# A change to a kernel

A Trainium2 kernel in raw Bass. Each change is traced through the code before it is run; then its result is given, and at the end why.

## The inputs

From the reference program:

~~~python
D_MODEL = 2048
BATCH = 1
SEQ = 256
DEPTH = 2
EXPAND = 2
W_MIX = EXPAND * D_MODEL
W_CONV = W_MIX // 2
CONV_GROUPS = 16
CONV_WIDTH = 3
N_RET_HEADS = 8
W_RET = W_MIX - W_CONV
RET_DV = W_RET // N_RET_HEADS
RET_DK = RET_DV // 2
W_QK = N_RET_HEADS * RET_DK
RET_CHUNK = 128
ROPE_THETA = 10000.0
NORM_EPS = 1e-6
W_IN_SPLITS = (W_CONV, W_CONV, W_CONV, W_CONV, W_QK, W_QK, W_RET, W_RET)
W_IN_TOTAL = sum(W_IN_SPLITS)
kernel_name = "hybrid_shortconv_retention_parallel_heads"
_drawn_inputs = setup_inputs
def setup_inputs(seed: int = 0) -> dict:
    key = jax.random.key(seed)
    ks = jax.random.split(key, 12)
    f32 = jnp.float32
    x = jax.random.normal(ks[0], (BATCH, SEQ, D_MODEL), f32)
    c = jax.random.normal(ks[1], (BATCH, D_MODEL), f32)
    offset = jax.random.randint(ks[2], (BATCH, 1), 0, 1024, dtype=jnp.int32)
    positions = jnp.arange(SEQ, dtype=jnp.int32)[None, :] + offset
    norm_pre = 1.0 + 0.05 * jax.random.normal(ks[3], (DEPTH, D_MODEL), f32)
    norm_post = 1.0 + 0.05 * jax.random.normal(ks[4], (DEPTH, D_MODEL), f32)
    w_ada = 0.1 * D_MODEL ** -0.5 * jax.random.normal(ks[5], (DEPTH, D_MODEL, 3 * D_MODEL), f32)
    b_ada = 0.01 * jax.random.normal(ks[6], (DEPTH, 3 * D_MODEL), f32)
    w_in = D_MODEL ** -0.5 * jax.random.normal(ks[7], (DEPTH, D_MODEL, W_IN_TOTAL), f32)
    conv_w = CONV_WIDTH ** -0.5 * jax.random.normal(ks[8], (DEPTH, CONV_WIDTH, W_CONV), f32)
    gn_gain = 1.0 + 0.05 * jax.random.normal(ks[9], (DEPTH, W_RET), f32)
    w_out = W_MIX ** -0.5 * jax.random.normal(ks[10], (DEPTH, W_MIX, D_MODEL), f32)
    return {"x": x, "c": c, "positions": positions, "norm_pre": norm_pre, "norm_post": norm_post,
            "w_ada": w_ada, "b_ada": b_ada, "w_in": w_in, "conv_w": conv_w,
            "gn_gain": gn_gain, "w_out": w_out}
def setup_inputs(seed=0):
    import zlib
    import numpy as np
    out = dict(_drawn_inputs(seed))
    spreads = {}
    factors = {'norm_pre': 6.423, 'norm_post': 8.0, 'b_ada': 3.971, 'gn_gain': 200.0}
    for name, (base, spread) in spreads.items():
        noise = np.random.default_rng([zlib.crc32(name.encode()), seed]).standard_normal(out[name].shape)
        drawn = base * np.exp(spread * noise) if base else spread * noise
        out[name] = __import__('jax').numpy.asarray(drawn.astype(out[name].dtype))
    for name, factor in factors.items():
        out[name] = (out[name] * factor).astype(out[name].dtype)
    return out
~~~

## The kernel

This version passes the check below. Parts that the changes do not touch are left out, as marked.

~~~python
import math
from contextlib import ExitStack
import numpy as np
import concourse.bass as bass
from concourse import mybir
F32 = mybir.dt.float32
F32R = mybir.dt.float32r
I32 = mybir.dt.int32
ALU = mybir.AluOpType
ACT = mybir.ActivationFunctionType
P = 128
D = 2048
S = 256
LAYERS = 2
KT = D // P
NT = S // P
W_CONV = 2048
HEADS = 8
DK, DV = 128, 256
W_QK = HEADS * DK
CONV_K = 3
EPS = 1e-6
COL_GB, COL_GC, COL_U, COL_G = 0, W_CONV, 2 * W_CONV, 3 * W_CONV
COL_Q = 4 * W_CONV
COL_V = COL_Q + 2 * W_QK
COL_GR = COL_V + HEADS * DV
BLK = 512
TILES = BLK // P
CK = 4
GROUPS = KT // CK
SLOTS = 4
QK, VV, GC, UU, GB, GG, GR = range(7)
BLOCKS = 7
TURNS = 4
CH_TURN = BLOCKS * GROUPS
CH_OUT = (2 * D // (CK * P)) * (D // BLK)
OUT_CH = 2 * D // (CK * P)
CH_LAYER = TURNS * CH_TURN + CH_OUT
POOL_G = 3
SQUARE_ORDER = (0, 1, 3, 2)
LEAD = 4
COL = 32
ADA_START = 8
ADA_TURN = (3, 1)
Z_TURN = 26
Z_OUT = D // P
Z_LAYER = TURNS * Z_TURN + Z_OUT
LO_TURN = 24
LO_LAYER = TURNS * LO_TURN + Z_OUT
PRM_B, PRM_PRE, PRM_POST, PRM_GN, PRM_C, PRM_CW = 0, 96, 128, 160, 192, 208
PRM = 304
def ada_before(layer):
    n = ADA_TURN[layer] * GROUPS
    at = [0] * (CH_TURN + LEAD)
    for i in range(n):
        at[LEAD + 1 + (i * (CH_TURN - LEAD)) // n] += 1
    return at
def mod_points(layer):
    return (GC, GB, GR) if layer == 0 else (GR,)
def build(nc, x, c, positions, norm_pre, norm_post, w_ada, b_ada, w_in, conv_w, gn_gain, w_out,
          consts, decay, out):
    ctx = ExitStack()
    with ctx:
        def sb(name, shape, dt=F32):
            return ctx.enter_context(nc.sbuf_tensor(name, shape, dt))
        def sem(name):
            return ctx.enter_context(nc.semaphore(name))
        xT = sb("xT", [P, KT, S])
        H = sb("H", [P, KT, 2 * S], F32R)
        Y2 = sb("Y2", [P, KT, 2 * S], F32R)
        yr = sb("yr", [P, KT, S])
        stage = sb("stage", [P, SLOTS, CK, BLK])
# ... lines 73 to 76 left out
        bufC = sb("bufC", [P, 4, S])
        cu = sb("cu", [P, 4, S + 2])
        v_sb = sb("v_sb", [P, NT, 2 * DV])
        sg = sb("sg", [P, 4, S])
        p_sb = sb("p_sb", [P, 2, 3 * P])
        lo_sb = sb("lo_sb", [P, 2, S])
        dec = sb("dec", [P, 2, S])
        cos_t = sb("cos_t", [P, S])
        sin_t = sb("sin_t", [P, S])
        acc = sb("acc", [P, BLK])
# ... lines 87 to 94 left out
        c_cols = sb("c_cols", [P, KT, COL])
# ... lines 96 to 105 left out
        Z = [ctx.enter_context(nc.psum_tensor(f"Z{t}", [P, 2 * S], F32)) for t in range(4)]
        SC = [ctx.enter_context(nc.psum_tensor(f"SC{t}", [P, 2 * S], F32)) for t in range(2)]
        IN = [ctx.enter_context(nc.psum_tensor(f"IN{t}", [P, 2 * S], F32)) for t in range(2)]
        s_par = sem("params_loaded")
        s_x = sem("x_loaded")
        s_pos = sem("positions_loaded")
        s_dec = sem("decay_loaded")
        s_stage = [sem(f"stage_loaded{i}") for i in range(SLOTS)]
        s_k = [sem(f"k_columns_loaded{i}") for i in range(GROUPS)]
        s_used = sem("stage_used")
# ... lines 116 to 119 left out
        s_z = sem("z_free")
        s_swap = sem("qk_swapped")
        s_rope = sem("rope_done")
        s_sgr = sem("silu_gr_done")
        s_sc = sem("scores_done")
        s_p = sem("p_done")
        s_in = sem("inner_done")
        s_mv = sem("head_stats_done")
        s_rs = sem("head_rstd_done")
        s_yn = sem("heads_normalised")
        s_tr = sem("heads_transposed")
        s_yr = sem("yret_done")
# ... lines 132 to 139 left out
        s_acc = sem("ada_acc_done")
# ... lines 141 to 156 left out
        s_adapart = sem("ada_chunk_multiplied")
# ... lines 158 to 176 left out
        s_held = {e: sem(f"{e}_held") for e in ("sp", "dve", "pool")}
        block = ctx.enter_context(nc.Block())
        def hold(eng, name):
            eng.sem_inc(s_held[name], 1)
        class Steps:
            def __init__(self, eng, s):
                self.eng, self.s, self.n, self.turn, self.per = eng, s, 0, None, 0
            def then(self, ins):
                ins.then_inc(self.s, 1)
                self.n += 1
                self.last = self.n if self.turn is None else self.n + self.turn * self.per
            def wait(self):
                self.eng.wait_ge(self.s, self.last)
            def loop(self, turn, per):
                self.turn, self.per, self.at = turn, per, self.n
            def end(self, turns):
                assert self.n - self.at == self.per, (self.n - self.at, self.per)
                self.n += self.per * (turns - 1)
                self.turn = None
        def stage_pos(layer, j, w):
            base = ADA_START * GROUPS
            for earlier in range(layer):
                base += TURNS * (CH_TURN + ADA_TURN[earlier] * GROUPS) + CH_OUT
            return base + w + sum(ada_before(layer)[:w + 1]) + j * (CH_TURN + ADA_TURN[layer] * GROUPS)
        def out_pos(layer, nb, w):
            return stage_pos(layer, TURNS, 0) + OUT_CH * nb + w
        def ck(layer, j, w):
            return CH_LAYER * layer + w + j * CH_TURN
        def ck_out(layer, nb, w):
            return CH_LAYER * layer + TURNS * CH_TURN + w + nb * OUT_CH
        def z_at(layer, j, b):
            return 4 + Z_LAYER * layer + 4 * b - (2 if b > VV else 0) + j * Z_TURN
        def zlo_at(layer, j, b):
            return LO_LAYER * layer + 4 * b - (4 if b > VV else 0) + j * LO_TURN
        def z_out(layer, nb):
            return 4 + Z_LAYER * layer + TURNS * Z_TURN + nb * 4
        def zlo_out(layer, nb):
            return LO_LAYER * layer + TURNS * LO_TURN + nb * 4
        def ada_no(layer, j, m):
            return ADA_START + (TURNS * ADA_TURN[0] if layer else 0) + m + j * ADA_TURN[layer]
        def ada_bank(b):
            return SC[1] if b == GC else IN[1]
        def out_banks(g):
            return (Z[0:2], Z[2:4], SC, Z[0:2])[g]
        ADA_WHAT = (((0, 2), (1, 1), (1, 0)), ((1, 2),))
        @block.sync
        def _(sp):
            def load(slot, pos, dst, src, first=False):
                if not first:
                    sp.wait_ge(s_used, pos - SLOTS + 1)
                    hold(sp, "sp")
                sp.dma_start(dst, src).then_inc(s_stage[slot], 16)
            def rows(w, kc):
                return w[kc * CK * P:(kc + 1) * CK * P, :].rearrange("(a p) n -> p a n", p=P)
            sp.dma_start(ident[:, :], consts).then_inc(s_par, 16)
            pr = yr[:, :, :].rearrange("p t s -> p (t s)")
            for l in range(LAYERS):
# ... lines 234 to 239 left out
                sp.dma_start(bufA[48 * l:48 * l + 48, 2, 0:P],
                             conv_w[l, :, :].rearrange("k (r q) -> (k r) q", q=P)).then_inc(s_par, 16)
            sp.dma_start(bufA[96:112, 1, 0:P], c[0, :].rearrange("(r q) -> r q", q=P)).then_inc(s_par, 16)
            pos = 0
            for g in range(GROUPS):
                for part in (1, 0):
                    for kc in range(GROUPS):
                        col = part * D + g * BLK
                        if pos >= SLOTS:
                            sp.wait_ge(s_adapart, pos - SLOTS + 1)
                        load(pos % SLOTS, pos, stage[:, pos % SLOTS, :, :],
                             rows(w_ada[0, :, :], kc)[:, :, col:col + BLK], first=True)
                        if pos == SLOTS - 1:
                            for i in range(NT):
                                sp.dma_start(pr[:, i * D:(i + 1) * D], x[0, i * P:(i + 1) * P, :]).then_inc(s_x, 16)
                        pos += 1
            sp.wait_ge(s_adapart, GROUPS * ADA_START)
            sp.dma_start(dec[:, :, :], decay[0, :, :, :]).then_inc(s_dec, 16)
            for l in range(LAYERS):
                before = ada_before(l)
                with sp.Fori(0, TURNS) as j:
                    slot0 = stage_pos(l, 0, 0) % SLOTS
                    assert slot0 == 0
                    ada = 0
                    for w in range(CH_TURN):
                        for i in range(before[w]):
                            al, part = ADA_WHAT[l][ada // GROUPS]
                            rel = stage_pos(l, 0, w) - before[w] + i
                            p = stage_pos(l, j, w) - before[w] + i
                            load(rel % SLOTS, p, stage[:, rel % SLOTS, :, :],
                                 rows(w_ada[al, :, :], ada % GROUPS)[:, :, bass.ds(j * BLK + part * D, BLK)])
                            ada += 1
                        rel, p = stage_pos(l, 0, w), stage_pos(l, j, w)
                        b, kc = divmod(w, GROUPS)
                        dst = stage[:, rel % SLOTS, :, :]
                        src = rows(w_in[l, :, :], kc)
                        if b == QK:
                            sp.wait_ge(s_used, p - SLOTS + 1)
                            hold(sp, "sp")
                            sp.dma_start(dst[:, :, 0:2 * DK], src[:, :, bass.ds(j * 2 * DK + COL_Q, 2 * DK)])\
                                .then_inc(s_stage[rel % SLOTS], 16)
                            sp.dma_start(dst[:, :, 2 * DK:], src[:, :, bass.ds(j * 2 * DK + COL_Q + W_QK, 2 * DK)])\
                                .then_inc(s_k[kc], 16)
                        else:
                            col = {VV: COL_V, GR: COL_GR, GC: COL_GC, UU: COL_U, GB: COL_GB, GG: COL_G}[b]
                            load(rel % SLOTS, p, dst, src[:, :, bass.ds(j * BLK + col, BLK)])
                        if w == CH_TURN - 4:
                            sp.wait_ge(s_p, 2 * TURNS * l + 2 + 2 * j)
                            hold(sp, "sp")
                            sp.dma_start(dec[:, :, :], decay[bass.ds(j + 1, 1), :, :, :]
                                         .rearrange("o p h s -> p (o h) s")).then_inc(s_dec, 16)
                for kc in range(GROUPS):
                    sp.sem_inc(s_k[kc], 16)
                with sp.Fori(0, D // BLK) as nb:
# ... lines 294 to 296 left out
            for g in range(GROUPS):
                for i in range(NT):
                    sp.wait_ge(s_oc[i], g + 1)
                    sp.dma_start(out[0, i * P:(i + 1) * P, g * BLK:(g + 1) * BLK],
                                 stage[:, i, g, :]).then_inc(s_out, 16)
            sp.wait_ge(s_out, 16 * GROUPS * NT)
        @block.scalar
        def _(act):
            def split(slot, value, w, n, block=GROUPS):
                parity = w % 2
                act.wait_ge(s_stage[slot], value)
                for h in range(2):
                    act.wait_ge(s_pe, 4 * n + (4 if h or w % block == 1 else 2))
                    nc.scalar.copy(w_hi[:, 2 * parity + h, :, :],
                                   stage[:, slot, 2 * h:2 * h + 2, :]).then_inc(s_hi, 1)
            def z_low(pe, t, zlo, z):
                act.wait_ge(s_pe, pe)
                act.wait_ge(s_z, z)
                nc.scalar.copy(lo_sb[:, t % 2, :], Z[t][:, S:2 * S]).then_inc(s_zlo, 1)
            def ada_hi(k):
                act.wait_ge(s_acc, k + 1)
                act.wait_ge(s_mm, k)
                nc.scalar.copy(acc_hi[:, :], acc[:, :]).then_inc(s_ahi, 1)
            def x_squares(base, k):
                for i, g in enumerate(SQUARE_ORDER):
                    if k and g == POOL_G:
                        act.wait_ge(s_xp, k)
                    else:
                        act.wait_ge(s_xn, base + g + 1)
                    if i >= 2:
                        act.wait_ge(s_xsum, KT * k + 4 * (i - 1))
                    nc.scalar.activation((bufA, bufB)[i % 2][:, :, :], xT[:, 4 * g:4 * g + 4, :],
                                         ACT.Square).then_inc(s_xsq, 1)
            def h_hi(l, g):
                for t in range(4):
                    k = 4 * g + t
                    act.wait_ge(s_hf, KT * l + k + 1)
                    nc.scalar.activation(H[:, k, 0:S], (bufA, bufB)[g % 2][:, t, :], ACT.Identity,
                                         bias=mod[:, 48 * l + k:48 * l + k + 1]).then_inc(s_hhi, 1)
            act.dma_start(bufC[:, 0, :].bitcast(I32),
                          positions.rearrange("a s -> (a s)").partition_broadcast(P)).then_inc(s_pos, 16)
            act.wait_ge(s_tpc, 4)
            nc.scalar.activation(c_cols[:, :, 0], prm[:, PRM_C:PRM_C + KT], ACT.Silu).then_inc(s_cs, 1)
            nc.scalar.activation(c_silu[:, :], prm[:, PRM_C:PRM_C + KT], ACT.Silu).then_inc(s_cs, 1)
            for g in range(GROUPS):
                for i in range(2):
                    act.wait_ge(s_tp, 3 + 2 * g + i + 1)
                    nc.scalar.copy(xT[:, 4 * g + 2 * i:4 * g + 2 * i + 2, :],
                                   (SC, IN)[g % 2][i][:, :].rearrange("p (t s) -> p t s", t=2)).then_inc(s_xc, 1)
            act.wait_ge(s_xc, 2 * GROUPS)
            act.sem_inc(s_xn, GROUPS)
            def first_split(l, w):
                p = stage_pos(l, 0, w)
                act.wait_ge(s_k[w], 16 * ((TURNS + 1) * l + 1))
                split(p % SLOTS, 16 * (p // SLOTS + 1), w, ck(l, 0, w))
            x_squares(0, 0)
# ... lines 353 to 355 left out
            act.wait_ge(s_tab, 1)
            nc.scalar.activation(sin_t[:, :], bufC[:, 1, :], ACT.Sin).then_inc(s_sin, 1)
            nc.scalar.activation(cos_t[:, :], bufC[:, 1, :], ACT.Sin, scale=0.5).then_inc(s_sin, 1)
            for g in range(1, GROUPS):
                ada_hi(2 * g)
                ada_hi(2 * g + 1)
                if g == GROUPS - 1:
                    first_split(0, 0)
                h_hi(0, g)
            for l in range(LAYERS):
                before = ada_before(l)
                span = CH_TURN + ADA_TURN[l] * GROUPS
                if l:
                    for g in range(GROUPS):
                        h_hi(l, g)
                for w in range(1 if l == 0 else 2, LEAD):
                    first_split(l, w)
                with act.Fori(0, TURNS) as j:
                    seen = 0
                    for w in range(LEAD, CH_TURN + LEAD):
                        rel = stage_pos(l, 0, w)
                        if w >= CH_TURN:
                            act.wait_ge(s_k[w - CH_TURN], j * 16 + 16 * ((TURNS + 1) * l + 2))
                        split(rel % SLOTS, j * (16 * span // SLOTS) + 16 * (rel // SLOTS + 1), w, ck(l, j, w))
                        seen += before[w]
# ... lines 381 to 383 left out
                        if (b, w % GROUPS) == (GC, 3):
                            act.wait_ge(s_rs, TURNS * l + 1 + j)
                            for q in range(4):
                                ins = nc.scalar.activation(bufC[:, q, :], IN[q // 2][:, (q % 2) * DV:(q % 2 + 1) * DV],
                                                           ACT.Identity, bias=nb4[:, q:q + 1], scale=rs4[:, q:q + 1])
                            ins.then_inc(s_yn, 1)
                        if (b, w % GROUPS) == (GG, 3):
                            act.wait_ge(s_y, TURNS * l + 1 + j)
                            nc.scalar.copy(Y2[:, bass.ds(j * 4, 4), 0:S], bufC[:, :, :]).then_inc(s_yhi, 1)
                        if w % GROUPS:
                            continue
# ... lines 395 to 457 left out
        def _(dve):
            me = Steps(dve, s_vd)
            V = nc.vector
            def split(slot, parity, n, rest=None):
                for h in range(2):
                    dve.wait_ge(s_hi, 2 * n + h + 1)
                    ins = V.tensor_tensor(w_lo[:, 2 * parity + h, :, :], stage[:, slot, 2 * h:2 * h + 2, :],
                                          w_hi[:, 2 * parity + h, :, :].bitcast(F32), ALU.subtract)
                    ins.then_inc(s_lo, 1)
                if rest:
                    rest()
                dve.wait_ge(s_lo, 2 * n + 2)
                used(2 if rest else 1)
# ... lines 471 to 484 left out
            def ada_low(k):
                dve.wait_ge(s_ahi, k + 1)
                V.tensor_tensor(acc_lo[:, :], acc[:, :], acc_hi[:, :].bitcast(F32), ALU.subtract).then_inc(s_alo, 1)
            def used(count=1):
                dve.sem_inc(s_used, count)
            def mods(k, col, bank):
                dve.wait_ge(s_mm, k + 1)
                V.tensor_tensor(mod[:, bass.ds(col, 4)], ada_bank(bank)[:, 0:8:2], prm[:, bass.ds(col, 4)], ALU.add)\
                    .then_inc(s_mod, 1)
            def z_out_of(t, zlo, dst):
                dve.wait_ge(s_zlo, zlo)
                V.tensor_tensor(dst, Z[t][:, 0:S], lo_sb[:, t % 2, :], ALU.add).then_inc(s_z, 1)
            def rstd(k, bank):
                by_token = diag.rearrange("p (i q) -> p i q", i=NT)
                every = ident[:, 0:P].rearrange("p (o q) -> p o q", o=1).broadcast_to([P, NT, P])
                me.then(V.tensor_tensor(by_token, bank[:, 0:S].rearrange("p (i q) -> p i q", i=NT), every, ALU.mult))
                me.wait()
                me.then(V.tensor_reduce(var2[:, :], by_token, mybir.AxisListType.X, ALU.add))
                me.wait()
                me.then(V.tensor_scalar(var2[:, :], var2[:, :], 1.0 / D, EPS, ALU.mult, ALU.add))
                me.wait()
                dve.sem_inc(s_var, 1)
                dve.wait_ge(s_pow, k)
                for i in range(NT):
                    ins = V.tensor_scalar(diag[:, i * P:(i + 1) * P], ident[:, 0:P], rs2[:, i:i + 1], None, ALU.mult)
                ins.then_inc(s_diag, 1)
                dve.wait_ge(s_rt, k)
            def spread(bank):
                return bank[:, S:2 * S].rearrange("p (o s) -> p o s", o=1).broadcast_to([P, 4, S])
            def h_scale(l, g):
                gains = ga[:, 4 * g:4 * g + 4]
                me.then(V.scalar_tensor_tensor(gains, mod[:, 48 * l + KT + 4 * g:48 * l + KT + 4 * g + 4],
                                               1.0, prm[:, PRM_PRE + KT * l + 4 * g:PRM_PRE + KT * l + 4 * g + 4],
                                               ALU.add, ALU.mult))
                me.wait()
                for t in range(4):
                    k = 4 * g + t
                    V.scalar_tensor_tensor((bufA, bufB)[g % 2][:, t, :], xT[:, k, :], ga[:, k:k + 1], SC[0][:, S:2 * S],
                                           ALU.mult, ALU.mult).then_inc(s_hf, 1)
            def h_low(l, g):
                for t in range(4):
                    k = 4 * g + t
                    dve.wait_ge(s_hhi, KT * l + k + 1)
                    V.scalar_tensor_tensor(H[:, k, S:2 * S], (bufA, bufB)[g % 2][:, t, :], mod[:, 48 * l + k:48 * l + k + 1],
                                           H[:, k, 0:S].bitcast(F32), ALU.add, ALU.subtract).then_inc(s_h, 1)
# ... lines 530 to 546 left out
            for k in range(ADA_START):
                g, part = k // 2, 1 - k % 2
                dve.wait_ge(s_adapart, GROUPS * (k + 1))
                V.tensor_copy(acc[:, :], Z[2 + k % 2][:, :]).then_inc(s_acc, 1)
                ada_low(k)
                mods(k, KT * part + 4 * g, 1)
                if k == 1:
                    dve.wait_ge(s_xsum, KT)
                    rstd(1, SC[0])
                if k == ADA_START - 1:
                    split(stage_pos(0, 0, 0) % SLOTS, 0, ck(0, 0, 0))
                if part == 0:
                    dve.wait_ge(s_mod, k + 1)
                    h_scale(0, g)
                    h_low(0, g)
            for l in range(LAYERS):
                yhi0 = l * (TURNS + GROUPS)
                before = ada_before(l)
                span = CH_TURN + ADA_TURN[l] * GROUPS
                for w in range(1 if l == 0 else 2, LEAD):
                    split(stage_pos(l, 0, w) % SLOTS, w % 2, ck(l, 0, w))
                with dve.Fori(0, TURNS) as j:
                    me.loop(j, PER_TURN[l])
                    seen = 0
# ... lines 571 to 647 left out
                def out_block(nb, first=False, last=False):
                    for w in range(LEAD if first else 1, OUT_CH + (0 if last and l == LAYERS - 1 else 1)):
                        split(w % SLOTS, w % 2, ck_out(l, nb, w))
                        if first and w < LEAD + GROUPS:
                            q = 4 * (w - LEAD)
                            dve.wait_ge(s_yhi, yhi0 + TURNS + w - LEAD + 1)
                            V.tensor_tensor(H[:, q:q + 4, S:2 * S], yr[:, q:q + 4, :],
                                            H[:, q:q + 4, 0:S].bitcast(F32), ALU.subtract).then_inc(s_hr, 1)
                    for t in range(TILES):
                        z_out_of(t, zlo_out(l, nb) + t + 1,
                                 yr[:, bass.ds(nb * 4 + t, 1), :].rearrange("p o s -> p (o s)"))
# ... lines 659 to 687 left out
        def _(pool):
            me = Steps(pool, s_pd)
            G = nc.gpsimd
            def step(ins):
                me.then(ins)
                me.wait()
            def rstd(k):
                pool.wait_ge(s_var, k)
                G.tensor_tensor(rs2[:, :], var2[:, :], mhalf[:, 0:NT], ALU.pow).then_inc(s_pow, 1)
# ... lines 697 to 723 left out
            def all4(t):
                return t[:, :].rearrange("p (o s) -> p o s", o=1).broadcast_to([P, 4, S])
# ... lines 726 to 766 left out
        def _(pe):
            T = nc.tensor
            I = ident[:, 0:P]
            def order(tiles, last):
                if last:
                    return [(t, a) for t in range(tiles) for a in range(CK)]
                return [(t, 2 * h + a) for h in range(2) for t in range(tiles) for a in range(2)]
            def chunk(parity, n, kc, rhs, z, nk=GROUPS, h=None):
                for t, a in order(TILES, kc == nk - 1):
                    if kc == 0 and a == 0:
                        pe.wait_ge(s_z, z(t))
                    if t == 0 and a % 2 == 0:
                        pe.wait_ge(s_lo, 2 * n + a // 2 + 1)
                        if h is not None:
                            pe.wait_ge(s_h, h + CK * kc + a + 2)
                    wh = w_hi[:, 2 * parity + a // 2, a % 2, t * P:(t + 1) * P]
                    wl = w_lo[:, 2 * parity + a // 2, a % 2, t * P:(t + 1) * P]
                    act = rhs(CK * kc + a)
                    start = kc == 0 and a == 0
                    stop = kc == nk - 1 and a == CK - 1
                    if start:
                        T.matmul(Z[t][:, :], wh, act, start=True, stop=False)
                    ins = T.matmul(Z[t][:, 0:S], wl, act[:, 0:S], start=False, stop=False)
                    if not start:
                        ins = T.matmul(Z[t][:, :], wh, act, start=False, stop=stop)
                    if kc == nk - 1 and a == CK - 1:
                        ins.then_inc(s_pe, 1)
                    elif kc < nk - 1 and a % 2 and t == TILES - 1:
                        ins.then_inc(s_pe, 2)
            def v_chunk(parity, n, kc, z):
                for i, a in order(NT, kc == GROUPS - 1):
                    if kc == 0 and a == 0:
                        pe.wait_ge(s_z, z(i))
                    if i == 0 and a % 2 == 0:
                        pe.wait_ge(s_lo, 2 * n + a // 2 + 1)
                    wh = w_hi[:, 2 * parity + a // 2, a % 2, :]
                    wl = w_lo[:, 2 * parity + a // 2, a % 2, :]
                    hh = H[:, CK * kc + a, i * P:(i + 1) * P]
                    hl = H[:, CK * kc + a, S + i * P:S + (i + 1) * P]
                    T.matmul(Z[i][:, :], hh, wh, start=kc == 0 and a == 0, stop=False)
                    T.matmul(Z[i][:, :], hh, wl, start=False, stop=False)
                    ins = T.matmul(Z[i][:, :], hl, wh, start=False,
                                   stop=kc == GROUPS - 1 and a == CK - 1)
                    if kc == GROUPS - 1 and a == CK - 1:
                        ins.then_inc(s_pe, 2)
                    elif kc < GROUPS - 1 and a % 2 and i == NT - 1:
                        ins.then_inc(s_pe, 2)
            def ada_sum(k, b):
                pe.wait_ge(s_alo, k + 1)
                for t in range(TILES):
                    T.matmul(ada_bank(b)[:, 2 * t:2 * t + 2], acc_hi[:, t * P:(t + 1) * P], ones_r[:, :], start=True, stop=False)
                    ins = T.matmul(ada_bank(b)[:, 2 * t:2 * t + 2], acc_lo[:, t * P:(t + 1) * P], ones_r[:, :], start=False, stop=True)
                ins.then_inc(s_mm, 1)
            def spread(k, banks):
                pe.wait_ge(s_diag, k)
                for bank, done in zip(banks, (s_rt, s_rt2)):
                    T.matmul(bank[:, S:2 * S], ones[:, :], diag, start=True, stop=True).then_inc(done, 1)
            def keep_clock(n):
                for _ in range(n):
                    T.matmul(Z[0][:, 0:P], ones[:, :], ones[:, :], start=True, stop=True)
            def x_sum(k):
                for g in range(GROUPS):
                    pe.wait_ge(s_xsq, GROUPS * k + g + 1)
                    for t in range(4):
                        T.matmul(SC[0][:, 0:S], ones[:, :], (bufA, bufB)[g % 2][:, t, :], start=g == 0 and t == 0,
                                 stop=g == 3 and t == 3).then_inc(s_xsum, 1)
# ... lines 833 to 835 left out
            def x_transposes():
                pe.wait_ge(s_x, 32)
                rows = yr[:, :, :].rearrange("p t s -> p (t s)")
                for g in range(GROUPS):
# ... lines 840 to 845 left out
                                ins = T.transpose((SC, IN)[g % 2][i][:, q * S + tok * P:q * S + (tok + 1) * P],
                                                  rows[:, col:col + P], I)
                        ins.then_inc(s_tp, 1)
            pe.sem_inc(s_pe, 8)
            pe.wait_ge(s_tpc, 5)
            pe.wait_ge(s_cs, 2)
            for k in range(ADA_START):
                if k >= 2:
                    pe.wait_ge(s_acc, k - 1)
                for kc in range(GROUPS):
                    pe.wait_ge(s_stage[kc], 16 * (k + 1))
                    for a in range(CK):
                        ins = T.matmul(Z[2 + k % 2][COL * a:COL * (a + 1), :], c_cols[:, CK * kc + a, :], stage[:, kc, a, :],
                                       start=kc == 0, stop=kc == GROUPS - 1)
                    ins.then_inc(s_adapart, 1)
                    if (k, kc) == (3, 0):
                        spread(1, SC[:1])
# ... lines 863 to 867 left out
                    if k > 1:
                        pe.wait_ge(s_mod, k - 1)
                    ada_sum(k - 1, GR)
            pe.wait_ge(s_mod, ADA_START - 1)
            ada_sum(ADA_START - 1, GR)
            for l in range(LAYERS):
                with nc.Fori(0, TURNS, engines=(mybir.EngineType.PE,), hint_back_edge=True) as j:
                    for b in range(BLOCKS):
                        pb = b - 1 if b else GR
                        z0 = z_at(l, j, b) - (2 if pb == VV else 4)
                        for kc in range(GROUPS):
                            w = GROUPS * b + kc
                            z = lambda t: z0 + min(t + 1, 2 if pb == VV else 4)
                            if b == VV:
                                v_chunk(w % 2, ck(l, j, w), kc, z)
                            else:
                                chunk(w % 2, ck(l, j, w), kc, lambda k: H[:, k, :], z, h=KT * l if b == QK else None)
                        if b == VV:
                            pe.wait_ge(s_rope, TURNS * l + 1 + j)
                            pe.wait_ge(s_yr, 4 * TURNS * l + 4 + 4 * j)
                            for h in range(2):
                                q, k = bufC[:, h, :], bufC[:, 2 + h, :]
                                T.matmul(SC[h][:, 0:S], k[:, 0:P], q, start=True, stop=True)
                                T.matmul(SC[h][:, S:S + P], k[:, P:S], q[:, P:S], start=True, stop=True).then_inc(s_sc, 1)
                        if b == GC:
                            for h in range(2):
                                pe.wait_ge(s_p, 2 * TURNS * l + h + 1 + 2 * j)
                                pe.wait_ge(s_z, z_at(l, j, GC))
                                v0, v1 = (v_sb[:, i, h * DV:(h + 1) * DV] for i in range(NT))
                                T.matmul(IN[h][:, 0:DV], p_sb[:, h, 0:P], v0, start=True, stop=True)
                                T.matmul(IN[h][:, DV:2 * DV], p_sb[:, h, P:2 * P], v0, start=True, stop=False)
                                T.matmul(IN[h][:, DV:2 * DV], p_sb[:, h, 2 * P:3 * P], v1, start=False, stop=True)\
                                    .then_inc(s_in, 1)
                        if b == UU:
                            pe.wait_ge(s_yn, TURNS * l + 1 + j)
                            for h in range(2):
                                for e in range(2):
                                    for i in range(NT):
                                        ins = T.transpose(SC[h][:, e * S + i * P:e * S + (i + 1) * P],
                                                          bufC[:, 2 * h + i, e * P:(e + 1) * P], I)
                                ins.then_inc(s_tr, 1)
                        if b in mod_points(l):
                            ada_sum(ada_no(l, j, mod_points(l).index(b)), b)
                def src(k):
                    return Y2[:, k, :] if k < KT else H[:, k - KT, :]
                for nb in range(D // BLK):
                    if nb == 1:
                        pe.wait_ge(s_mod, ada_no(l, TURNS, 0))
                    for w in range(OUT_CH):
                        if nb == 0:
# ... lines 918 to 921 left out
                        chunk(w % 2, ck_out(l, nb, w), w, src, lambda t: z_out(l, nb) - 4 + t + 1, nk=OUT_CH)
                pe.wait_ge(s_opre, (D // BLK - 1) * (l + 1))
                for t in range(2):
                    T.matmul(IN[0][:, 0:S], ones[:, :], bufB[:, t, :], start=t == 0, stop=False)
# ... lines 926 to 949 left out
PER_TURN = [ADA_TURN[l] * GROUPS * CK + 4 + (CONV_K - 1) * TILES for l in range(LAYERS)]
FRONT = 3
CONV_STEPS = ((UU, 2), (GB, 0), (GB, 2))
# ... lines 953 to 961 left out
    dec = np.where(diff[None] >= 0, gamma[:, None, None] ** np.maximum(diff, 0)[None], 0.0) * DK ** -0.5
    dec = dec.reshape(TURNS, 2, P, S).transpose(0, 2, 1, 3)
    dec = np.concatenate([dec, dec[:1]])
    return cst, np.ascontiguousarray(dec.astype(np.float32))
_INS = ["x", "c", "positions", "norm_pre", "norm_post", "w_ada", "b_ada", "w_in", "conv_w", "gn_gain", "w_out"]
def kernel(**inputs):
# ... lines 968 to 971 left out
    for name in _INS:
        a = np.ascontiguousarray(inputs[name])
        arrays[f"in_{name}"] = a
        args.append(nc.dram_tensor(f"in_{name}", a.shape, mybir.dt.from_np(a.dtype), kind="ExternalInput").ap())
    for name, a in zip(("consts", "decay"), constants()):
        arrays[name] = a
        args.append(nc.dram_tensor(name, a.shape, F32, kind="ExternalInput").ap())
    args.append(nc.dram_tensor("out", (1, S, D), F32, kind="ExternalOutput").ap())
# ... lines 980 to 983 left out
~~~

## The check

Each version is built for the chip and then run in the instruction-level simulator with its race detector on. The run must end, and the outputs must be finite and agree with the reference within bounds. A version can fail by a data race, a semaphore race, a deadlock, NaN or inf, wrong values, a read of memory that it has not written, or a refusal by the build. The simulator fills memory that was never written with NaN and refuses most reads of bytes that still belong to an earlier tile. The race detector takes semaphore waits and drains, with what follows from them, as order. Queue order serves between TensorE's matmuls and transposes, except in the row-tile case below; on another engine it does not order a compute instruction's write after an earlier compute instruction's read, whatever the distance. It also counts as data races, when nothing orders them, two engines on one PSUM bank and 32-partition quadrant, reads included; two matmuls from different row tiles of one tiling mode into one bank and quadrant; and two Pool instructions in which different Q7 cores both read or both write the same 16 partitions, the cores being counted from each operand's start partition. A wait on an engine's compute instruction covers its earlier compute instructions. Most reads of SBUF or PSUM bytes last written under another tensor's name are refused, padding included.

## Change 1, to the kernel above

~~~diff
--- before.py
+++ after.py
@@ -198,6 +198,8 @@
             for earlier in range(layer):
                 base += TURNS * (CH_TURN + ADA_TURN[earlier] * GROUPS) + CH_OUT
             return base + w + sum(ada_before(layer)[:w + 1]) + j * (CH_TURN + ADA_TURN[layer] * GROUPS)
+        def start_pos(w):
+            return GROUPS * (ADA_START - LEAD + 1) + w * (GROUPS + 1)
         def out_pos(layer, nb, w):
             return stage_pos(layer, TURNS, 0) + OUT_CH * nb + w
         def ck(layer, j, w):
@@ -214,6 +216,8 @@
             return LO_LAYER * layer + TURNS * LO_TURN + nb * 4
         def ada_no(layer, j, m):
             return ADA_START + (TURNS * ADA_TURN[0] if layer else 0) + m + j * ADA_TURN[layer]
+        def row_bank(k):
+            return Z[2 + k] if k < 2 else (IN[0], SC[1])[k % 2]
         def ada_bank(b):
             return SC[1] if b == GC else IN[1]
         def out_banks(g):
@@ -240,54 +244,67 @@
                 sp.dma_start(bufA[48 * l:48 * l + 48, 2, 0:P],
                              conv_w[l, :, :].rearrange("k (r q) -> (k r) q", q=P)).then_inc(s_par, 16)
             sp.dma_start(bufA[96:112, 1, 0:P], c[0, :].rearrange("(r q) -> r q", q=P)).then_inc(s_par, 16)
+            def load_qk(l, j, kc, slot):
+                dst, src = stage[:, slot, :, :], rows(w_in[l, :, :], kc)
+                sp.dma_start(dst[:, :, 0:2 * DK], src[:, :, bass.ds(j * 2 * DK + COL_Q, 2 * DK)])\
+                    .then_inc(s_stage[slot], 16)
+                sp.dma_start(dst[:, :, 2 * DK:], src[:, :, bass.ds(j * 2 * DK + COL_Q + W_QK, 2 * DK)])\
+                    .then_inc(s_k[kc], 16)
             pos = 0
-            for g in range(GROUPS):
-                for part in (1, 0):
-                    for kc in range(GROUPS):
+            for k in range(ADA_START):
+                g, part = k // 2, 1 - k % 2
+                for kc in range(GROUPS + (1 if k >= ADA_START - LEAD else 0)):
+                    first_w = k - (ADA_START - LEAD)
+                    if pos >= SLOTS:
+                        if pos - SLOTS in [start_pos(w) for w in range(LEAD)]:
+                            sp.wait_ge(s_used, GROUPS * ADA_START + first_w)
+                        else:
+                            old = pos - SLOTS - sum(start_pos(w) < pos - SLOTS for w in range(LEAD))
+                            sp.wait_ge(s_adapart, old + 1)
+                    if kc == GROUPS:
+                        assert pos == start_pos(first_w)
+                        load_qk(0, 0, first_w, pos % SLOTS)
+                    else:
                         col = part * D + g * BLK
-                        if pos >= SLOTS:
-                            sp.wait_ge(s_adapart, pos - SLOTS + 1)
                         load(pos % SLOTS, pos, stage[:, pos % SLOTS, :, :],
                              rows(w_ada[0, :, :], kc)[:, :, col:col + BLK], first=True)
-                        if pos == SLOTS - 1:
-                            for i in range(NT):
-                                sp.dma_start(pr[:, i * D:(i + 1) * D], x[0, i * P:(i + 1) * P, :]).then_inc(s_x, 16)
-                        pos += 1
+                    if pos == SLOTS - 1:
+                        for i in range(NT):
+                            sp.dma_start(pr[:, i * D:(i + 1) * D], x[0, i * P:(i + 1) * P, :]).then_inc(s_x, 16)
+                    pos += 1
             sp.wait_ge(s_adapart, GROUPS * ADA_START)
             sp.dma_start(dec[:, :, :], decay[0, :, :, :]).then_inc(s_dec, 16)
+            def turn(l, j, first=0):
+                before = ada_before(l)
+                ada = 0
+                for w in range(first, CH_TURN):
+                    for i in range(before[w]):
+                        al, part = ADA_WHAT[l][ada // GROUPS]
+                        rel = stage_pos(l, 0, w) - before[w] + i
+                        p = stage_pos(l, j, w) - before[w] + i
+                        load(rel % SLOTS, p, stage[:, rel % SLOTS, :, :],
+                             rows(w_ada[al, :, :], ada % GROUPS)[:, :, bass.ds(j * BLK + part * D, BLK)])
+                        ada += 1
+                    slot, p = stage_pos(l, 0, w) % SLOTS, stage_pos(l, j, w)
+                    b, kc = divmod(w, GROUPS)
+                    if b == QK:
+                        sp.wait_ge(s_used, p - SLOTS + 1)
+                        hold(sp, "sp")
+                        load_qk(l, j, kc, slot)
+                    else:
+                        col = {VV: COL_V, GR: COL_GR, GC: COL_GC, UU: COL_U, GB: COL_GB, GG: COL_G}[b]
+                        load(slot, p, stage[:, slot, :, :],
+                             rows(w_in[l, :, :], kc)[:, :, bass.ds(j * BLK + col, BLK)])
+                    if w == CH_TURN - 4:
+                        sp.wait_ge(s_p, 2 * TURNS * l + 2 + 2 * j)
+                        hold(sp, "sp")
+                        sp.dma_start(dec[:, :, :], decay[bass.ds(j + 1, 1), :, :, :]
+                                     .rearrange("o p h s -> p (o h) s")).then_inc(s_dec, 16)
             for l in range(LAYERS):
-                before = ada_before(l)
-                with sp.Fori(0, TURNS) as j:
-                    slot0 = stage_pos(l, 0, 0) % SLOTS
-                    assert slot0 == 0
-                    ada = 0
-                    for w in range(CH_TURN):
-                        for i in range(before[w]):
-                            al, part = ADA_WHAT[l][ada // GROUPS]
-                            rel = stage_pos(l, 0, w) - before[w] + i
-                            p = stage_pos(l, j, w) - before[w] + i
-                            load(rel % SLOTS, p, stage[:, rel % SLOTS, :, :],
-                                 rows(w_ada[al, :, :], ada % GROUPS)[:, :, bass.ds(j * BLK + part * D, BLK)])
-                            ada += 1
-                        rel, p = stage_pos(l, 0, w), stage_pos(l, j, w)
-                        b, kc = divmod(w, GROUPS)
-                        dst = stage[:, rel % SLOTS, :, :]
-                        src = rows(w_in[l, :, :], kc)
-                        if b == QK:
-                            sp.wait_ge(s_used, p - SLOTS + 1)
-                            hold(sp, "sp")
-                            sp.dma_start(dst[:, :, 0:2 * DK], src[:, :, bass.ds(j * 2 * DK + COL_Q, 2 * DK)])\
-                                .then_inc(s_stage[rel % SLOTS], 16)
-                            sp.dma_start(dst[:, :, 2 * DK:], src[:, :, bass.ds(j * 2 * DK + COL_Q + W_QK, 2 * DK)])\
-                                .then_inc(s_k[kc], 16)
-                        else:
-                            col = {VV: COL_V, GR: COL_GR, GC: COL_GC, UU: COL_U, GB: COL_GB, GG: COL_G}[b]
-                            load(rel % SLOTS, p, dst, src[:, :, bass.ds(j * BLK + col, BLK)])
-                        if w == CH_TURN - 4:
-                            sp.wait_ge(s_p, 2 * TURNS * l + 2 + 2 * j)
-                            hold(sp, "sp")
-                            sp.dma_start(dec[:, :, :], decay[bass.ds(j + 1, 1), :, :, :]
-                                         .rearrange("o p h s -> p (o h) s")).then_inc(s_dec, 16)
+                if l == 0:
+                    turn(0, 0, first=LEAD)
+                with sp.Fori(1 if l == 0 else 0, TURNS) as j:
+                    turn(l, j)
                 for kc in range(GROUPS):
                     sp.sem_inc(s_k[kc], 16)
                 with sp.Fori(0, D // BLK) as nb:
@@ -346,7 +363,7 @@
             act.wait_ge(s_xc, 2 * GROUPS)
             act.sem_inc(s_xn, GROUPS)
             def first_split(l, w):
-                p = stage_pos(l, 0, w)
+                p = stage_pos(l, 0, w) if l else start_pos(w)
                 act.wait_ge(s_k[w], 16 * ((TURNS + 1) * l + 1))
                 split(p % SLOTS, 16 * (p // SLOTS + 1), w, ck(l, 0, w))
             x_squares(0, 0)
@@ -356,19 +373,19 @@
             act.wait_ge(s_tab, 1)
             nc.scalar.activation(sin_t[:, :], bufC[:, 1, :], ACT.Sin).then_inc(s_sin, 1)
             nc.scalar.activation(cos_t[:, :], bufC[:, 1, :], ACT.Sin, scale=0.5).then_inc(s_sin, 1)
-            for g in range(1, GROUPS):
-                ada_hi(2 * g)
-                ada_hi(2 * g + 1)
-                if g == GROUPS - 1:
-                    first_split(0, 0)
-                h_hi(0, g)
+            for k in range(2, ADA_START):
+                ada_hi(k)
+                if ADA_START - LEAD <= k < ADA_START - 1:
+                    first_split(0, k - (ADA_START - LEAD))
+                if k % 2:
+                    h_hi(0, k // 2)
             for l in range(LAYERS):
                 before = ada_before(l)
                 span = CH_TURN + ADA_TURN[l] * GROUPS
                 if l:
                     for g in range(GROUPS):
                         h_hi(l, g)
-                for w in range(1 if l == 0 else 2, LEAD):
+                for w in range(LEAD - 1 if l == 0 else 2, LEAD):
                     first_split(l, w)
                 with act.Fori(0, TURNS) as j:
                     seen = 0
@@ -547,14 +564,15 @@
             for k in range(ADA_START):
                 g, part = k // 2, 1 - k % 2
                 dve.wait_ge(s_adapart, GROUPS * (k + 1))
-                V.tensor_copy(acc[:, :], Z[2 + k % 2][:, :]).then_inc(s_acc, 1)
+                V.tensor_copy(acc[:, :], row_bank(k)[:, :]).then_inc(s_acc, 1)
                 ada_low(k)
                 mods(k, KT * part + 4 * g, 1)
                 if k == 1:
                     dve.wait_ge(s_xsum, KT)
                     rstd(1, SC[0])
-                if k == ADA_START - 1:
-                    split(stage_pos(0, 0, 0) % SLOTS, 0, ck(0, 0, 0))
+                if ADA_START - LEAD <= k < ADA_START - 1:
+                    w = k - (ADA_START - LEAD)
+                    split(start_pos(w) % SLOTS, w % 2, ck(0, 0, w))
                 if part == 0:
                     dve.wait_ge(s_mod, k + 1)
                     h_scale(0, g)
@@ -563,8 +581,8 @@
                 yhi0 = l * (TURNS + GROUPS)
                 before = ada_before(l)
                 span = CH_TURN + ADA_TURN[l] * GROUPS
-                for w in range(1 if l == 0 else 2, LEAD):
-                    split(stage_pos(l, 0, w) % SLOTS, w % 2, ck(l, 0, w))
+                for w in range(LEAD - 1 if l == 0 else 2, LEAD):
+                    split((stage_pos(l, 0, w) if l else start_pos(w)) % SLOTS, w % 2, ck(l, 0, w))
                 with dve.Fori(0, TURNS) as j:
                     me.loop(j, PER_TURN[l])
                     seen = 0
@@ -846,6 +864,43 @@
                                 ins = T.transpose((SC, IN)[g % 2][i][:, q * S + tok * P:q * S + (tok + 1) * P],
                                                   rows[:, col:col + P], I)
                         ins.then_inc(s_tp, 1)
+            def turn(l, j, first=0):
+                for b in range(BLOCKS):
+                    pb = b - 1 if b else GR
+                    z0 = z_at(l, j, b) - (2 if pb == VV else 4)
+                    for kc in range(first if b == QK else 0, GROUPS):
+                        w = GROUPS * b + kc
+                        z = lambda t: z0 + min(t + 1, 2 if pb == VV else 4)
+                        if b == VV:
+                            v_chunk(w % 2, ck(l, j, w), kc, z)
+                        else:
+                            chunk(w % 2, ck(l, j, w), kc, lambda k: H[:, k, :], z, h=KT * l if b == QK else None)
+                    if b == VV:
+                        pe.wait_ge(s_rope, TURNS * l + 1 + j)
+                        pe.wait_ge(s_yr, 4 * TURNS * l + 4 + 4 * j)
+                        for h in range(2):
+                            q, k = bufC[:, h, :], bufC[:, 2 + h, :]
+                            T.matmul(SC[h][:, 0:S], k[:, 0:P], q, start=True, stop=True)
+                            T.matmul(SC[h][:, S:S + P], k[:, P:S], q[:, P:S], start=True, stop=True).then_inc(s_sc, 1)
+                    if b == GC:
+                        for h in range(2):
+                            pe.wait_ge(s_p, 2 * TURNS * l + h + 1 + 2 * j)
+                            pe.wait_ge(s_z, z_at(l, j, GC))
+                            v0, v1 = (v_sb[:, i, h * DV:(h + 1) * DV] for i in range(NT))
+                            T.matmul(IN[h][:, 0:DV], p_sb[:, h, 0:P], v0, start=True, stop=True)
+                            T.matmul(IN[h][:, DV:2 * DV], p_sb[:, h, P:2 * P], v0, start=True, stop=False)
+                            T.matmul(IN[h][:, DV:2 * DV], p_sb[:, h, 2 * P:3 * P], v1, start=False, stop=True)\
+                                .then_inc(s_in, 1)
+                    if b == UU:
+                        pe.wait_ge(s_yn, TURNS * l + 1 + j)
+                        for h in range(2):
+                            for e in range(2):
+                                for i in range(NT):
+                                    ins = T.transpose(SC[h][:, e * S + i * P:e * S + (i + 1) * P],
+                                                      bufC[:, 2 * h + i, e * P:(e + 1) * P], I)
+                            ins.then_inc(s_tr, 1)
+                    if b in mod_points(l):
+                        ada_sum(ada_no(l, j, mod_points(l).index(b)), b)
             pe.sem_inc(s_pe, 8)
             pe.wait_ge(s_tpc, 5)
             pe.wait_ge(s_cs, 2)
@@ -855,7 +910,7 @@
                 for kc in range(GROUPS):
                     pe.wait_ge(s_stage[kc], 16 * (k + 1))
                     for a in range(CK):
-                        ins = T.matmul(Z[2 + k % 2][COL * a:COL * (a + 1), :], c_cols[:, CK * kc + a, :], stage[:, kc, a, :],
+                        ins = T.matmul(row_bank(k)[COL * a:COL * (a + 1), :], c_cols[:, CK * kc + a, :], stage[:, kc, a, :],
                                        start=kc == 0, stop=kc == GROUPS - 1)
                     ins.then_inc(s_adapart, 1)
                     if (k, kc) == (3, 0):
@@ -868,46 +923,16 @@
                     if k > 1:
                         pe.wait_ge(s_mod, k - 1)
                     ada_sum(k - 1, GR)
+                if ADA_START - LEAD <= k < ADA_START - 1:
+                    w = k - (ADA_START - LEAD)
+                    chunk(w % 2, ck(0, 0, w), w, lambda k: H[:, k, :], lambda t: t + 1, h=0)
             pe.wait_ge(s_mod, ADA_START - 1)
             ada_sum(ADA_START - 1, GR)
             for l in range(LAYERS):
-                with nc.Fori(0, TURNS, engines=(mybir.EngineType.PE,), hint_back_edge=True) as j:
-                    for b in range(BLOCKS):
-                        pb = b - 1 if b else GR
-                        z0 = z_at(l, j, b) - (2 if pb == VV else 4)
-                        for kc in range(GROUPS):
-                            w = GROUPS * b + kc
-                            z = lambda t: z0 + min(t + 1, 2 if pb == VV else 4)
-                            if b == VV:
-                                v_chunk(w % 2, ck(l, j, w), kc, z)
-                            else:
-                                chunk(w % 2, ck(l, j, w), kc, lambda k: H[:, k, :], z, h=KT * l if b == QK else None)
-                        if b == VV:
-                            pe.wait_ge(s_rope, TURNS * l + 1 + j)
-                            pe.wait_ge(s_yr, 4 * TURNS * l + 4 + 4 * j)
-                            for h in range(2):
-                                q, k = bufC[:, h, :], bufC[:, 2 + h, :]
-                                T.matmul(SC[h][:, 0:S], k[:, 0:P], q, start=True, stop=True)
-                                T.matmul(SC[h][:, S:S + P], k[:, P:S], q[:, P:S], start=True, stop=True).then_inc(s_sc, 1)
-                        if b == GC:
-                            for h in range(2):
-                                pe.wait_ge(s_p, 2 * TURNS * l + h + 1 + 2 * j)
-                                pe.wait_ge(s_z, z_at(l, j, GC))
-                                v0, v1 = (v_sb[:, i, h * DV:(h + 1) * DV] for i in range(NT))
-                                T.matmul(IN[h][:, 0:DV], p_sb[:, h, 0:P], v0, start=True, stop=True)
-                                T.matmul(IN[h][:, DV:2 * DV], p_sb[:, h, P:2 * P], v0, start=True, stop=False)
-                                T.matmul(IN[h][:, DV:2 * DV], p_sb[:, h, 2 * P:3 * P], v1, start=False, stop=True)\
-                                    .then_inc(s_in, 1)
-                        if b == UU:
-                            pe.wait_ge(s_yn, TURNS * l + 1 + j)
-                            for h in range(2):
-                                for e in range(2):
-                                    for i in range(NT):
-                                        ins = T.transpose(SC[h][:, e * S + i * P:e * S + (i + 1) * P],
-                                                          bufC[:, 2 * h + i, e * P:(e + 1) * P], I)
-                                ins.then_inc(s_tr, 1)
-                        if b in mod_points(l):
-                            ada_sum(ada_no(l, j, mod_points(l).index(b)), b)
+                if l == 0:
+                    turn(0, 0, first=LEAD - 1)
+                with nc.Fori(1 if l == 0 else 0, TURNS, engines=(mybir.EngineType.PE,), hint_back_edge=True) as j:
+                    turn(l, j)
                 def src(k):
                     return Y2[:, k, :] if k < KT else H[:, k - KT, :]
                 for nb in range(D // BLK):
~~~

### Trace

**Step 1. Hunks in order.**
- `start_pos(w)` = 4·5 + 5w, giving stage positions 20, 25, 30, 35.
- `row_bank(k)`: k=0,1 → Z[2], Z[3]; even k≥2 → IN[0]; odd k≥2 → SC[1].
- SP start-up: 36 positions instead of 32. The QK chunks 0..3 of layer 0 are interleaved after ada rows 4..7. New waits are on `s_used` and on `s_adapart` through `old`.
- SP: turn body factored into `turn`. Turn 0 of layer 0 is peeled with `first=LEAD`; `Fori(1, TURNS)` follows.
- ACT: `first_split` uses `start_pos` for layer 0. The splits of w=0,1,2 move into k=4,5,6, and w=3 stays afterwards.
- DVE: copies from `row_bank(k)`. Splits of w=0,1,2 come after `mods(k)` for k=4,5,6.
- PE: turn body factored. Row products go to `row_bank(k)`, with a new `chunk` for w=0,1,2 at the end of iterations k=4,5,6. Turn 0 is peeled with `first=LEAD-1`.

**Step 2. Stage positions.** Rows k=0..3 take 0..15 and k=4 takes 16..19, then QK w=0 takes 20. k=5 takes 21..24, then 25. k=6 takes 26..29, then 30. k=7 takes 31..34, then 35. `assert pos == start_pos(first_w)` holds each time. Next, `stage_pos(0,0,4)` = 32 + 4 + `sum(before[:5])`. In `ada_before` the first nonzero entry is at index LEAD+1 = 5, so the sum is 0 and the position is 36. The steady state joins correctly.

**Step 3. SP release waits.** Pos 20 replaces 16: old = 16, so it waits for `s_adapart` ≥ 17, which is k=4, kc=0. Pos 21 waits for 18, pos 22 for 19 and pos 23 for 20. Pos 24 replaces 20, a start position, and waits for `s_used` ≥ 32 + 1 = 33. The base 32 is raised in unprinted lines, but the old loop's wait at p=36 (`s_used` ≥ 33, chunk at 32 split) fixes that accounting. The 33rd count is DVE's split of w=0. Pos 29 waits for 34 and pos 34 for 35, matching splits w=1 and w=2. As counts these are consistent.

**Step 4. Does PE read the slots where the rows now lie?** The row loop still has `pe.wait_ge(s_stage[kc], 16 * (k + 1))` and reads `stage[:, kc, a, :]`. For k=0..4 row chunk kc sits at slot kc: pos 16..19 are slots 0..3, the fifth load of each, value 80. These are correct. For k=5 chunk kc=0 is pos 21, slot 1, yet PE would read slot 0 after `s_stage[0]` ≥ 96. The sixth load of slot 0 is pos 20, the QK chunk. Half of that chunk reports on `s_k[0]`, for which this read never waits. So k=5 would read the wrong matrix, and its columns 256..511 would be unordered with a DMA write. This is a real fault, provided that PE reaches k=5.

**Step 5. Does PE reach k=5?** The end of iteration k=4 on PE runs in this order: four kc products (`s_adapart` reaches 20), `pe.wait_ge(s_mod, 3)`, `ada_sum(3, GR)`, then the new block. There w = 0, and `chunk(0, ck(0,0,0)=0, 0, ..., h=0)` starts. Its first trip, t=0 and a=0, has `pe.wait_ge(s_z, 1)`, then `pe.wait_ge(s_lo, 2*0 + 0 + 1)` = 1.

Who raises `s_lo`? The printed raise is DVE's `split`, `ins.then_inc(s_lo, 1)`. For w=0 it is called in DVE's iteration k=4.

**Step 6. DVE in iteration k=4.** In order:
- `dve.wait_ge(s_adapart, 20)` is met.
- The copy from IN[0] raises `s_acc` to 5.
- `ada_low(4)` waits for `s_ahi` ≥ 5. ACT's `ada_hi(4)` waits for `s_acc` ≥ 5 and `s_mm` ≥ 4; `ada_sum(3)` has supplied the fourth `s_mm`. Met.
- `mods(4, ...)` waits for `s_mm` ≥ 5.
- Only after that does `split(start_pos(0) % SLOTS, 0, 0)` come.

The fifth `s_mm` comes from `ada_sum(4, GR)`. PE issues `ada_sum(k - 1, GR)`, so `ada_sum(4)` is in iteration k=5, behind the `chunk` of iteration k=4.

**Step 7. Could an unprinted line break this ring?** Five PE lines before `if k > 1` are left out. `ada_sum(k - 1, GR)` runs once per k≥1, and `ada_sum(ADA_START - 1, GR)` once after the loop behind `s_mod` ≥ 7. `mods(k)` waits for exactly k+1, and the ACT side `ada_hi(k)` waits for k, so one increment per row is the accounting. `ada_sum(4)` also needs `s_alo` ≥ 5, hence row 4's copy and low part, so it cannot sit earlier than row 4's products. With four increments at the end of k=4, the value 5 cannot appear. Engine queues issue in order, so PE cannot step over its blocked matmul wait to `ada_sum(4)`; only weight loads are pulled ahead, by the Trainium skill's TensorE page.

The ring is PE (k=4, `s_lo` ≥ 1) → DVE (k=4, `s_mm` ≥ 5) → PE (k=5, `ada_sum(4)`).

**Step 8. The other engines at that point.** ACT finishes `ada_hi(4)` and `first_split(0, 0)`: `s_k[0]` ≥ 16, `s_stage[0]` ≥ 96, and `s_pe` was raised by 8 at the start. It then stops in `ada_hi(5)` on `s_acc` ≥ 6. SP stops at pos 24 on `s_used` ≥ 33, whose increment is also in DVE's blocked `split`. Nobody can help. The old order had no PE `chunk` before `ada_sum(7)`, and DVE's early split followed `mods(7)`, so PE owed it nothing.

**Step 9. Anything before k=4?** Rows 2 and 3 now write IN[0] and SC[1], which earlier held transposed x read by ACT. The placement of `x_transposes` and `x_sum` is partly left out, so the order between ACT's copies and the row 2 products cannot be fully closed. `x_sum` waits for squares made after `act.wait_ge(s_xc, 2 * GROUPS)`; if it precedes row 2, all copies are covered. Row 4 rewriting IN[0] waits for `s_acc` ≥ 3, the copy of row 2. `mods` reads IN[1], a different bank. Column tiles of one row product share a bank legally, since they are not row tiles.

**Step 10. Peeled turns.** `turn(0, 0, first=LEAD - 1)` on PE continues with w=3, and SP's starts at w=4. Both agree with the intended start-up and matter only beyond the ring.

**Step 11. Weighing.** The circular wait in row 4 is certain on every schedule and lies before the wrong-slot reads and unwaited QK half of row 5. A bank race at rows 2 and 3 is only possible, through unprinted order. The forecast is that the run stops with PE waiting on `s_lo` and DVE on `s_mm`.

Verdict before the run: it deadlocks (chance of passing: 2 in 100).

### Result

The version deadlocked.

~~~text
DeadlockException: Deadlock detected!
simulate(): machine quiescent with 9 timeline(s) still parked — deadlock:
  Core 0: PE waits for DVE, DVE waits for PE.
  The program has branches, so an instruction said to be still to come may never run.
  Core 0: PE is stuck at I-6305 (EventSemaphore, just before kernel.py:806): lo_done (Sem114) is 0 and must be >= 1. DVE I-3326 (TensorTensor, kernel.py:481) would add 1, but comes 1 instruction after I-3324, where DVE is stuck; 207 more instructions would add to it.
  Core 0: DVE is stuck at I-3324 (TensorTensor, kernel.py:509): ada_summed (Sem140) is 4 and must be >= 5. PE I-6373 (Matmult, kernel.py:836) would add 1, but comes 59 instructions after I-6305, where PE is stuck; 10 more instructions would add to it.
  Core 0: SP is stuck at I-112 (DMACopy, kernel.py:232): stage_used (Sem112) is 32 and must be >= 33. DVE I-3330 (EventSemaphore, just before kernel.py:567) would add 1, but comes 3 instructions after I-3324, where DVE is stuck; 103 more instructions would add to it.
  Core 0: ACT is stuck at I-1241 (EventSemaphore, just before kernel.py:336): ada_acc_done (Sem137) is 5 and must be >= 6. DVE I-3332 (TensorCopy, kernel.py:567) would add 1, but comes 4 instructions after I-3324, where DVE is stuck; 6 more instructions would add to it.
  Core 0: PL is stuck at I-5973 (TensorTensor,
~~~

## Trying a fix

Steps 5 to 7 found this ring: PE waits for `lo_done` 1, DVE in `mods(4)` for `ada_summed` 5. A repair must put `split` before `mods`: moving PE's `chunk` later leaves position 24 waiting for `s_used` 33. Step 4's wrong slots are mended too.

~~~diff
--- before.py
+++ after.py
@@ -567,11 +567,11 @@
                 V.tensor_copy(acc[:, :], row_bank(k)[:, :]).then_inc(s_acc, 1)
                 ada_low(k)
+                if ADA_START - LEAD <= k < ADA_START - 1:
+                    w = k - (ADA_START - LEAD)
+                    split(start_pos(w) % SLOTS, w % 2, ck(0, 0, w))
                 mods(k, KT * part + 4 * g, 1)
                 if k == 1:
                     dve.wait_ge(s_xsum, KT)
                     rstd(1, SC[0])
-                if ADA_START - LEAD <= k < ADA_START - 1:
-                    w = k - (ADA_START - LEAD)
-                    split(start_pos(w) % SLOTS, w % 2, ck(0, 0, w))
                 if part == 0:
                     dve.wait_ge(s_mod, k + 1)
@@ -909,7 +909,8 @@
                     pe.wait_ge(s_acc, k - 1)
                 for kc in range(GROUPS):
-                    pe.wait_ge(s_stage[kc], 16 * (k + 1))
+                    pos = GROUPS * k + kc + max(0, k - (ADA_START - LEAD))
+                    pe.wait_ge(s_stage[pos % SLOTS], 16 * (pos // SLOTS + 1))
                     for a in range(CK):
-                        ins = T.matmul(row_bank(k)[COL * a:COL * (a + 1), :], c_cols[:, CK * kc + a, :], stage[:, kc, a, :],
+                        ins = T.matmul(row_bank(k)[COL * a:COL * (a + 1), :], c_cols[:, CK * kc + a, :], stage[:, pos % SLOTS, a, :],
                                        start=kc == 0, stop=kc == GROUPS - 1)
                     ins.then_inc(s_adapart, 1)
~~~

`split(0)` now needs only ACT's `first_split(0, 0)`, so `s_lo` and `s_used` rise before `s_mm` 5 is asked for; rows 5 and 6 repeat the order. PE reads positions 21 to 24, 26 to 29 and 31 to 34 where SP puts them. The remaining risk lies in left-out lines: a user of `Z[0]` between the early chunks, such as `keep_clock`, or an order on the new row banks. That weighs less than the traced closure. Chance of passing: 85 in 100.

The patched version passed the check.

The run confirms that the patched version ends with outputs within bounds and no race found (not run on a chip). It cures the ring: `split` keeps its iteration and all of the change stays. That a repair "must put `split` before `mods`" was too strict: by the code, issuing `ada_sum(k)` on PE behind `ada_sum(k - 1, GR)` and ahead of the `chunk` of rows 4 to 6 would also open the ring, since it needs only `ada_low(k)` and `mods(k - 1)`, which DVE issues before `mods(k)`. That was not run. Given up is `mods(k)` ahead of `split` in rows 4 to 6, so it now also follows ACT's `first_split`. The hunk for slots and counts was tested only with the other, so its need rests on the code.

## Why change 1 failed

The rule is in the code and the message: each engine runs its own stream in order, and each of the two waits is met only behind the other. Before the change, PE ran no chunk before `ada_sum(ADA_START - 1, GR)`, so a split behind `mods` was harmless. A chip would be harmed too: the Trainium skill's hang page names unsatisfiable semaphore waits as a cause of hangs.

The trace in hindsight. The forecast of a deadlock was right, by the true cause. Steps 5 to 7 decided it, and step 8's values for SP and ACT also match. The reason that step 4 gives for an unordered read in row 5, repeated in step 11, is false: the QK half would not be unwaited. PE reaches row 5 only past the `chunk` of k=4, whose wait on `s_lo` follows DVE's wait on `s_hi`, and ACT raises that only after `act.wait_ge(s_k[w], ...)`, so position 20's write of columns 256..511 is ordered before the read. The read would still be unordered with a DMA write, over all its columns: position 24 also fills slot 0, and SP waits there for `s_used` ≥ 33, not for this read. The wrong slots of step 4 stand. They were never reached, so no run shows them failing; in the patched version PE takes slot and count from `pos`. Step 7's "one increment per row" was inferred past left-out PE lines; the value 4 confirms it at this point. Step 3's base of 32 rested on left-out lines too, and the message shows it. Step 9's doubt over rows 2 and 3 in IN[0] and SC[1] is settled for the simulator only: the patched version keeps `row_bank` and passes.

To carry over. When work is moved into an earlier loop iteration on several engines, write out each engine's order for one iteration and check that every increment its new wait needs is issued before any wait on what the blocked engine does later. When loads are interleaved into a ring, recompute each reader's slot and semaphore count.
